# A change to a kernel

A Trainium2 kernel in Tile. Each change is traced through the code before it is run; then its result is given, and at the end why.

## The inputs

From the reference program:

~~~python
D_MODEL = 1024
BATCH = 1
SEQ = 256
DEPTH = 2
REL_BUCKETS = 32
REL_MAX_EXACT = 16
REL_MAX_DIST = 128
ATTN_HEADS = 8
GLA_HEADS = 4
GLA_DK = 64
GLA_DV = 128
GLA_RANK = 16
GLA_TAU = 16.0
GLA_CHUNK = 64
SWA_HEADS = ATTN_HEADS
SWA_KV_HEADS = 2
SWA_DH = 64
SWA_WINDOW = 128
MOBA_HEADS = ATTN_HEADS
MOBA_KV_HEADS = 2
MOBA_DH = 128
MOBA_BLOCK = 256
MOBA_TOPK = 3
MOBA_Q_CHUNK = 32
EPS = 1e-6
A_WIDTH = GLA_HEADS * GLA_DV
B_WIDTH = SWA_HEADS * SWA_DH
C_WIDTH = MOBA_HEADS * MOBA_DH
EVEN_WIDTH = A_WIDTH + B_WIDTH
EVEN_SPLITS = (GLA_HEADS * GLA_DK, GLA_HEADS * GLA_DK, A_WIDTH, GLA_RANK, A_WIDTH,
               B_WIDTH, SWA_KV_HEADS * SWA_DH, SWA_KV_HEADS * SWA_DH, B_WIDTH)
EVEN_COLS = 2832
ODD_SPLITS = (C_WIDTH, MOBA_KV_HEADS * MOBA_DH, MOBA_KV_HEADS * MOBA_DH, C_WIDTH)
ODD_COLS = 2560
N_EVEN = (DEPTH + 1) // 2
N_ODD = DEPTH // 2
PLE_DIM = 256
N_EVEN_2 = (DEPTH + 1) // 2
N_ODD_2 = DEPTH // 2
DA_HEADS = 4
DA_HEAD_DIM = 64
ROPE_THETA = 500000.0
def setup_inputs(seed=0):
    out = dict(first_inputs(seed))
    for name, value in second_inputs(seed + 1).items():
        if name != "x":
            out[name + "_2"] = value
    for name, value in third_inputs(seed + 2).items():
        if name != "x":
            out[name + "_3"] = value
    return out
def setup_inputs(seed=0):
    import zlib
    import numpy as np
    out = dict(_drawn_inputs(seed))
    spreads = {}
    factors = {'c_ln_b_2': 2.748,
     'attn_norm_g_3': 2.7,
     'mla_q_norm_g_3': 8.0,
     'mla_kv_norm_g_3': 8.0,
     'ffn_norm_g_3': 4.087,
     'final_norm_g_3': 2.979}
    for name, (base, spread) in spreads.items():
        noise = np.random.default_rng([zlib.crc32(name.encode()), seed]).standard_normal(out[name].shape)
        drawn = base * np.exp(spread * noise) if base else spread * noise
        out[name] = jnp.asarray(drawn.astype(out[name].dtype))
    for name, factor in factors.items():
        out[name] = (out[name] * factor).astype(out[name].dtype)
    return out
~~~

## The kernel

This version passes the check below. Parts that the changes do not touch are left out, as marked.

~~~python
import math
from contextlib import ExitStack, contextmanager
import numpy as np
import concourse.bass as bass
import concourse.tile as tile
from concourse import mybir
F32 = mybir.dt.float32
F32R = mybir.dt.float32r
I32 = mybir.dt.int32
U32 = mybir.dt.uint32
AF = mybir.ActivationFunctionType
ALU = mybir.AluOpType
# ... lines 13 to 15 left out
P = 128
D = 1024
NEG = -1.0e30
FF = 2816
NE = 8
EPS = 1e-6
# ... lines 22 to 97 left out
def constants():
# ... lines 99 to 127 left out
    pos = np.arange(272, dtype=f)
    inv = {n: np.power(f(10000.0), -np.arange(n, dtype=f) / f(n)).astype(f) for n in (32, 16)}
    def table(rows, dim, cname, sname, cfill):
        half = dim // 2
# ... lines 132 to 141 left out
    def perm(name, src, dst):
        m = np.zeros((P, P), f)
        m[src, dst] = 1
        put(name, m)
    e, dd = np.arange(32), np.arange(64)
    perm("swap32", p, p // 64 * 64 + (p % 64 + 32) % 64)
    perm("swapm", 64 + e, 64 + (e + 16) % 32)
# ... lines 149 to 154 stand in the diff
        s.tc, s.nc, s.A = tc, tc.nc, A
        pool = lambda name, bufs, **kw: ctx.enter_context(tc.tile_pool(name=name, bufs=bufs, **kw))
        nc = s.nc
        s.n = 0
        s.cp = pool("cp", 1)
# ... lines 160 to 166 stand in the diff
        x = A["x"].rearrange("(t p) d -> p t d", p=P)
        ck = s.cp.tile([P, C_W["ck"]], F32, name="ck")
        s.ct["ck"] = ck
        nc.sync.dma_start(ck[:, :P], A["ck"][:, :P])
        for t in range(2):
            nc.sync.dma_start(s.h[:, t], x[:, t])
        s.pk = s.cp.tile([P, PK_W], F32, name="pk")
        nc.sync.dma_start(s.pk, A["pk"])
# ... lines 175 to 181 stand in the diff
            s.b8 = pool("b8", b8) if b8 else None
            s.b4 = pool("b4", b4) if b4 else None
            s.b2 = pool("b2", b2) if b2 else None
# ... lines 185 to 190 stand in the diff
    def consts(s, g):
        s.ct[g] = s.one.tile([P, C_W[g]], F32, name=s.nm(g))
        s.nc.sync.dma_start(s.ct[g], s.A[g])
    def c(s, name):
        g, o, w = C_OFF[name]
        return s.ct[g][:, o:o + w]
    def p(s, name):
        o, w = PK_OFF[name]
        return s.pk[:, o:o + w]
    def nm(s, b):
        s.n += 1
        return f"{b}{s.n}"
    def t8(s, shape, dt=F32):
        return s.b8.tile(shape, dt, tag="b8", name=s.nm("b8_"))
    def t4(s, shape, dt=F32):
        return s.b4.tile(shape, dt, tag="b4", name=s.nm("b4_"))
    def t2(s, shape, dt=F32):
        return s.b2.tile(shape, dt, tag="b2", name=s.nm("b2_"))
    def t1(s, shape, dt=F32):
# ... lines 210 to 215 stand in the diff
        return s.ps("mm", shape)
    def acc(s, shape=(P, 512)):
        return s.ps("acc", shape)
    def x_pair(s, tag, shape):
        return tuple(s.xp.tile(shape, F32R, tag=f"{tag}{q}", name=s.nm(f"{tag}{q}_")) for q in "hl")
    def load(s, src, kper, n):
        m = kper * n
        raw = s.raws[s.nraw % len(s.raws)].tile([P, s.UE], F32, tag="raw", name=s.nm("raw"))
        s.nraw += 1
        s.nc.sync.dma_start(raw[:, :m].rearrange("p (k n) -> p k n", k=kper), src.rearrange("(k p) n -> p k n", p=P))
        return raw, kper, n
    def split(s, raw, kper, n, pad=0):
# ... lines 228 to 231 left out
        hi = s.his[i].tile([P, s.UE], F32R, tag="hi", name=s.nm("hi"))
        lo = s.los[i].tile([P, s.UE], F32R, tag="lo", name=s.nm("lo"))
# ... lines 234 to 242 left out
    def pieces(s, W, k0, kc, c0, n):
        kper = max(1, min(kc, s.UE // n))
        return [(k, W[(k0 + k) * P:(k0 + min(k + kper, kc)) * P, c0:c0 + n], min(kper, kc - k)) for k in range(0, kc, kper)]
    def units(s, W, k0, kc, c0, n, pre=()):
        for i, (k, src, kp) in enumerate(s.pieces(W, k0, kc, c0, n)):
            raw = pre[i] if i < len(pre) else s.load(src, kp, n)
# ... lines 249 to 256 left out
    def TS(s, W, kc, c0, n, xs, toks, outs, pre=()):
        xh, xl = xs
        for k, hi, lo in s.units(W, 0, kc, c0, n, pre):
            for i, o in enumerate(toks):
                s.mm3(outs[i], xh[:, k, o:o + P], xl[:, k, o:o + P], hi, lo, k == 0, k == kc - 1)
# ... lines 262 to 267 left out
    def WS(s, W, kc, c0, n, xs, nblk, tok0=0, ntok=256, tag="fil"):
        per = 2 if ntok <= 256 else 1
        banks = [s.ps(tag, [P, 2, 256] if per == 2 else [P, ntok]) for _ in range(-(-nblk // per))]
        blocks = [(banks[j // per][:, j % per] if per == 2 else banks[j], j * P, j // per) for j in range(nblk)]
        started = set()
        for k, hi, lo in s.units(W, 0, kc, c0, n):
            s.WS_mm(blocks, k, kc, hi, lo, xs, tok0, ntok, started)
        return banks
    def rsqrt(s, ms, n, rows=P):
        nc = s.nc
        y, t, hm = s.ts(n)[:rows], s.ts(n)[:rows], s.ts(n)[:rows]
        ti = s.ts(n, I32)[:rows]
# ... lines 280 to 299 stand in the diff
            nc.scalar.copy(hi, ps)
            nc.vector.tensor_tensor(out=lo, in0=ps, in1=hi.bitcast(F32), op=ALU.subtract)
        else:
            nc.scalar.activation(hi, ps, AF.Copy, scale=scale)
            nc.vector.scalar_tensor_tensor(lo, ps, scale, hi.bitcast(F32), op0=ALU.mult, op1=ALU.subtract)
# ... lines 305 to 322 stand in the diff
        ps = s.mm([P, 2, P])
        for t in range(2):
            nc.vector.tensor_scalar(dg[:, t], s.ident, r[:, t:t + 1], None, op0=ALU.mult)
        for t in range(2):
            nc.tensor.matmul(ps[:, t], lhsT=s.c("ones"), rhs=dg[:, t], start=(t == 0), stop=True, skip_group_check=True)
        nc.scalar.copy(rb, ps.rearrange("p a b -> p (a b)"))
        return rb
    def bc(s, rb, n=2):
        return rb[:, None, :].to_broadcast([P, n, rb.shape[1]])
    def bcast(s, name):
# ... lines 333 to 360 stand in the diff
        else:
            s.nc.vector.tensor_copy(out, ps)
    def probs(s, q, k, add, heads, ns, init, sink=None):
        nc = s.nc
        E = [s.t2([P, 2, n]) for n in ns]
        mx, neg, sm = s.ts(4), s.ts(4), s.ts(4)
# ... lines 367 to 384 left out
        if sink is not None:
            es = s.ts(4)
# ... lines 387 to 426 left out
    def head_norm_T(s, ops, gate, gain, Y, y0):
        nc = s.nc
        ssq, ms = s.ts(8), s.ts(8)
        for t in range(2):
            sq = s.t2([P, 4, 128])
# ... lines 432 to 436 left out
        for t in range(2):
            for hh in range(4):
                cs, rc = slice(hh * P, (hh + 1) * P), r[:, 4 * t + hh:4 * t + hh + 1]
# ... lines 440 to 451 left out
    def rel_tables(s, Bm, Bs):
# ... lines 453 to 456 left out
        ps = s.mm()
        nc.tensor.matmul(ps[:8, :384], lhsT=s.p("rel_bias")[:32, :8], rhs=s.c("bk_onehot")[:32], start=True, stop=True)
        rows = s.t2([8, 384])
# ... lines 460 to 463 left out
        rev = s.t8([P, 8, 256])
        nc.sync.dma_start(rev, bass.AP(tensor=a.tensor, offset=a.offset, ap=[[1, P], [384, 8], [1, 256]]))
        for i in range(4):
            ps = s.mm([P, 2, 256])
# ... lines 468 to 489 stand in the diff
        nc.vector.tensor_tensor(out=adT, in0=ad[:, :256], in1=rb, op=ALU.mult)
        sg = s.t4([P, 2, 512])
        for t in range(2):
            nc.scalar.activation(sg[:, t], ag[t], AF.Silu, scale=r[:, t:t + 1])
        z = s.mm([P, 2, 256])
        for j in range(2):
            nc.tensor.matmul(z[:, j], lhsT=s.p("w_up")[:, j * P:(j + 1) * P], rhs=adT, start=(j == 0), stop=True, skip_group_check=True)
        zb, az = s.t2([P, 2, 256]), s.t2([P, 2, 256])
# ... lines 498 to 500 left out
        nc.scalar.activation(az, az, AF.Exp, scale=-1.0)
# ... lines 502 to 511 left out
        nc.scalar.activation(eb, bsf, AF.Exp, scale=1.0 / 16)
        nc.scalar.activation(enb, bsf, AF.Exp, scale=-1.0 / 16)
        dlf = dl.rearrange("p a b -> p (a b)")
        nc.scalar.activation(dlf, dlf, AF.Exp, scale=1.0 / 16)
# ... lines 516 to 524 left out
        for par in range(2):
            rr = slice(par * 64, par * 64 + 64)
# ... lines 527 to 541 left out
        for k, hi, lo in s.units(W, 0, 8, 2064, 256):
# ... lines 543 to 552 left out
        kp = s.t4([P, 2, 2, 256])
# ... lines 554 to 566 left out
        for n in range(1, 4):
            t, c = (n - 1) // 2, (n - 1) % 2
            kv = s.mm([P, 2, 256])
            for j in range(2):
                rr = slice(c * 64, c * 64 + 64)
                nc.tensor.matmul(kv[:, j], lhsT=kdT[rr, 2 * t + j], rhs=av[rr, t, j * 256:(j + 1) * 256], start=(j == 0), stop=True, skip_group_check=True)
            for j in range(2):
                for a in range(2):
                    rr, cc = slice(a * 64, a * 64 + 64), slice(a * 128, a * 128 + 128)
# ... lines 576 to 596 left out
        Y = s.x_pair("Y", [P, 8, 256])
# ... lines 598 to 604 left out
        s.attn_T(lambda h_, t: qT[:, h_ // 2, t * P:(t + 1) * P],
                 lambda h_, n: kp[:, h_ // 4, h_ % 2, :n],
# ... lines 607 to 609 left out
        gT = s.t4([P, 4, 256])
        for i, b in enumerate(s.WS(W, 8, 2320, 512, X, 4)):
            nc.vector.tensor_tensor(out=gT[:, 2 * i:2 * i + 2], in0=b, in1=s.bc(rb), op=ALU.mult)
            nc.scalar.activation(gT[:, 2 * i:2 * i + 2], gT[:, 2 * i:2 * i + 2], AF.Silu)
# ... lines 614 to 626 stand in the diff
            for t in range(2):
                s.mm3(vp[:, t], X[0][:, k, t * P:(t + 1) * P], X[1][:, k, t * P:(t + 1) * P], hi[:, 256:], lo[:, 256:], k == 0 and t == 0, k == 7, True)
        rb = s.spread(r)
        kT, cv = s.t2([P, 2, 256]), s.t2([P, 2, 256])
        nc.vector.tensor_tensor(out=kT, in0=kps, in1=s.bc(rb), op=ALU.mult)
        for t in range(2):
            nc.scalar.activation(cv[:, t], vp[:, t], AF.Copy, scale=r[:, t:t + 1])
        qT = s.t8([P, 8, 256])
# ... lines 635 to 648 left out
        gT = s.t8([P, 8, 256])
        for pn in range(2):
            for i, b in enumerate(s.WS(W, 8, 1536 + pn * 512, 512, X, 4)):
                g = gT[:, pn * 4 + 2 * i:pn * 4 + 2 * i + 2]
                nc.vector.tensor_tensor(out=g, in0=b, in1=s.bc(rb), op=ALU.mult)
                nc.scalar.activation(g, g, AF.Silu)
        Y = s.x_pair("Y", [P, 8, 256])
        for i in range(4):
# ... lines 657 to 681 stand in the diff
                nc.vector.tensor_tensor(out=sl, in0=a[i], in1=s.bc(rb), op=ALU.mult)
                nc.scalar.activation(sl, sl, AF.Silu)
                nc.vector.tensor_tensor(out=hd, in0=b[i], in1=sl, op=ALU.mult)
                s.split_sb(hp[0][:, 2 * i:2 * i + 2], hp[1][:, 2 * i:2 * i + 2], hd)
            if pend is not None:
# ... lines 687 to 696 stand in the diff
        nc.sync.dma_start(pin, A["p_2"][i, 0].rearrange("(t p) d -> p t d", p=P))
        pT = [s.t2([P, 2, 256], F32R) for _ in range(2)]
        s.tok_to_T(pin, 2, None, pT, 0)
        for nb in range(2):
            o = [s.ps(tag), s.ps(tag)]
# ... lines 702 to 721 stand in the diff
        nc.sync.dma_start(pi_, s.A["positions_2"])
        pf = s.ts(2)
        nc.vector.tensor_copy(pf, pi_)
        ang, k, t, sn, cs = (s.t1([P, 16]) for _ in range(5))
# ... lines 726 to 736 left out
        nc.scalar.activation(t, ang, AF.Sin, scale=0.5)
        nc.vector.tensor_tensor(out=t, in0=t, in1=t, op=ALU.mult)
        nc.vector.tensor_scalar(cs, t, -2.0, 1.0, op0=ALU.mult, op1=ALU.add)
        return sn, cs
    def c0(s):
# ... lines 742 to 748 stand in the diff
        lp = s.p("lam")
        for i in range(2):
            nc.vector.scalar_tensor_tensor(lt, lp[:, 128 * i:128 * i + 64], 1.0, lp[:, 128 * i + 64:128 * i + 128],
                                           op0=ALU.mult, op1=ALU.mult, accum_out=lam[:, i:i + 1])
        nc.scalar.activation(lam, lam, AF.Exp)
        nc.vector.tensor_scalar(la, lam[:, 0:1], lam[:, 1:2], 0.8 - 0.6 * math.exp(-0.0), op0=ALU.subtract, op1=ALU.add)
        nc.vector.tensor_scalar(sub8, s.p("subln"), 0.8, None, op0=ALU.mult)
        qk = s.t8([P, 2, 2, 512])
# ... lines 757 to 781 left out
        kp = s.t8([P, 2, 4, 256])
        nc.gpsimd.memset(kp, 0.0)
        for i in range(2):
            for j in range(0, 4, 2):
# ... lines 786 to 791 left out
                else:
                    for c in range(2):
                        rr = slice(c * 64, c * 64 + 64)
# ... lines 795 to 812 left out
        Y = s.x_pair("Y", [P, 8, 256])
        s.head_norm_T([o.rearrange("p a b -> p (a b)") for o in ops], None, sub8, Y, 0)
        rb = s.spread(r)
# ... lines 816 to 821 left out
        for i, b in enumerate(s.WS(W, 8, 2560, 512, X, 4)):
            nc.vector.tensor_tensor(out=z[:, 2 * i:2 * i + 2, 2:], in0=b, in1=cg[:, 2 * i:2 * i + 2], op=ALU.mult)
        for i, b in enumerate(s.WS(W, 8, 1536, 512, X, 4)):
            nc.vector.tensor_tensor(out=bg[:, 2 * i:2 * i + 2], in0=b, in1=s.bc(rb), op=ALU.mult)
        cw = s.p("conv_w")
        for j in range(4):
            ca = s.t2([P, 256])
            nc.vector.tensor_scalar(ca, z[:, j, 2:258], cw[:, 3 * j + 2:3 * j + 3], None, op0=ALU.mult)
            for d in (1, 0):
# ... lines 831 to 860 stand in the diff
        vv, u = s.t8([P, 2, D]), s.t8([P, 2, D])
        su = s.ts(4)
        for pn in (2, 3, 0, 1):
            o = [s.ps(("acc", "fil")[pn % 2]) for _ in range(2)]
            s.TS(W, 8, pn * 512, 512, X, [0, P], o)
            for t in range(2):
                if pn >= 2:
                    nc.scalar.activation(vv[:, t, (pn - 2) * 512:(pn - 1) * 512], o[t], AF.Gelu, scale=r[:, t:t + 1],
                                         accum_out=su[:, 2 * t + pn - 2:2 * t + pn - 1])
# ... lines 870 to 875 left out
        mu, nmu, ssq, ms = s.ts(2), s.ts(2), s.ts(2), s.ts(2)
# ... lines 877 to 879 left out
        for t in range(2):
            junk = s.t4([P, D])
# ... lines 882 to 887 left out
        Y = s.x_pair("Y", [P, 8, 256])
        bs = s.p("b_s")
        for j in range(2):
            for t in range(2):
                ps = s.mm([P, 4, 128])
                for i in range(4):
                    gg = 4 * j + i
                    nc.tensor.matmul(ps[:, i], lhsT=wst[:, gg], rhs=vv[:, t, gg * P:(gg + 1) * P], start=(i == 0), stop=True, skip_group_check=True)
                for i in range(4):
                    gg = 4 * j + i
# ... lines 898 to 954 stand in the diff
        nc.tensor.matmul(pp[:, 1], lhsT=s.c("tris"), rhs=Am[:, 1], start=False, stop=True, skip_group_check=True)
        nc.tensor.matmul(pp[:, 2], lhsT=s.c("ones"), rhs=Am[:, 0], start=False, stop=False, skip_group_check=True)
        nc.tensor.matmul(pp[:, 2], lhsT=s.c("ones"), rhs=Am[:, 1], start=False, stop=True, skip_group_check=True)
        pos = mo([P, 2, 8])
        nc.vector.tensor_copy(pos, pp[:, 0:2])
# ... lines 960 to 992 stand in the diff
                for t in range(2):
                    nc.tensor.transpose(ps[:, c, t * P:(t + 1) * P], G[:, j + c, t * P:(t + 1) * P].bitcast(F32), s.ident)
            s.evac(j // 2, GT[:, j:j + 2], ps)
    def gather(s, N, G, e):
        nc = s.nc
        xg = s.t4([P, D])
        for nb in range(2):
            ps = s.mm()
            cs = slice(nb * 512, (nb + 1) * 512)
# ... lines 1002 to 1007 left out
        X = [s.t4([P, 8, 128], F32R) for _ in range(2)]
# ... lines 1009 to 1014 left out
    def expert(s, e, X, GT, gt, prev, mid):
        nc, A, h = s.nc, s.A, s.h
        w1, w3, w2 = A["moe_w1_2"][0, e], A["moe_w3_2"][0, e], A["moe_w2_2"][0, e]
        y = []
        pend = prev
# ... lines 1020 to 1026 left out
        def second(g0, nblk, hp):
# ... lines 1028 to 1036 left out
            for nb in range(2):
                cs = slice(nb * 512, (nb + 1) * 512)
                s.split_ps(Yp[0][:, cs], Yp[1][:, cs], y[nb], None)
            for nb in range(2):
                for t in range(2):
                    cs = slice(nb * 512, (nb + 1) * 512)
# ... lines 1043 to 1046 left out
        for g0 in range(0, FF // P, 4):
            nblk = min(4, FF // P - g0)
            n = nblk * P
            a, b = s.ps("ab"), s.ps("ab")
# ... lines 1051 to 1060 left out
            pend = (lambda nblk=nblk, hd=hd: turn(nblk, hd)), (lambda hp, g0=g0, nblk=nblk: second(g0, nblk, hp))
# ... lines 1062 to 1072 left out
    def attn3(s, q, k, V, Vm, add, Y, y0):
# ... lines 1074 to 1077 left out
        def second(j, got):
# ... lines 1079 to 1093 left out
            o2 = s.acc([P, 256])
# ... lines 1095 to 1103 left out
    def v_tiles(s, outs, r):
        nc = s.nc
        V, Vm = s.t4([P, 2, 512]), s.t2([P, 512])
        nc.gpsimd.memset(Vm, 0.0)
        nc.vector.tensor_copy(Vm[:16], outs[0][:16])
        for t in range(2):
            if r is None:
                s.evac(t, V[:, t], outs[1 + t])
            else:
                nc.scalar.activation(V[:, t], outs[1 + t], AF.Copy, scale=r[:, t:t + 1])
        return V, Vm
# ... lines 1115 to 1128 stand in the diff
        s.consts("c3")
        W = A["w_in_3"][0]
        c3 = s.c
        TOK = [0, 16, 144]
        mt = s.t4([16, D])
        nc.sync.dma_start(mt, A["meta_tokens_3"])
        mq, ssq, ms = s.t4([16, D]), s.ts(1), s.ts(1)
        nc.scalar.activation(mq, mt, AF.Square, accum_out=ssq[:16])
        nc.vector.tensor_scalar(ms[:16], ssq[:16], 1.0 / D, EPS, op0=ALU.mult, op1=ALU.add)
        rm = s.rsqrt(ms[:16], 1, 16)
        nc.vector.tensor_scalar(mt, mt, rm, None, op0=ALU.mult)
        mps = s.mm([P, 8, 16])
        for k in range(8):
# ... lines 1142 to 1148 stand in the diff
        nc.gpsimd.memset(rb[:, :16], 1.0)
        nc.gpsimd.tensor_copy(rb[:, 16:], rb0)
        for nme in ("cki", "ski", "c64", "s64", "cmc", "cms"):
            nc.gpsimd.tensor_tensor(out=c3(nme), in0=c3(nme), in1=rb, op=ALU.mult)
        Y = s.x_pair("Y", [P, 8, 256])
        kib = s.mm([P, 272])
        started = set()
        for k, hi, lo in s.units(W, 0, 8, 2408, 128):
# ... lines 1157 to 1162 left out
        for par in range(2):
            rr = slice(par * 64, par * 64 + 64)
# ... lines 1165 to 1174 left out
        cq = s.ps("acc", [P, 2, 256])
        ckv, krp = s.ps("fil", [P, 272]), s.ps("fil", [P, 272])
        st = [set(), set()]
        for k, hi, lo in s.units(W, 0, 8, 0, 448):
# ... lines 1179 to 1181 left out
        for t in range(2):
# ... lines 1183 to 1192 left out
            for it in range(8):
                m8 = s.ts(8)
# ... lines 1195 to 1207 left out
        nc.scalar.activation(ckg, ckg, AF.Copy, scale=s.p("mla_kv_norm"))
# ... lines 1209 to 1219 left out
        ms = s.ts(5)
# ... lines 1221 to 1251 left out
        (_, hi, lo), = s.units(A["w_ukv_3"][0], 0, 1, 0, 1024)
# ... lines 1253 to 1270 left out
        for jp in range(2):
            for j, b in enumerate(s.WS(W, 8, 928 + jp * 256, 256, X, 2, 0, 272)):
                o = s.rope_T(b[:, None, :], c3("c64"), c3("s64"), s.ident, c3("swap32"))
                for par in range(2):
                    rr = slice(par * 64, par * 64 + 64)
                    s.evac(par, kse[rr, par, 2 * jp + j], o[rr, 0])
        outs = [s.ps("fil"), s.ps("fil"), s.mm()]
        s.TS(W, 8, 1440, 512, X, TOK, outs)
# ... lines 1279 to 1293 stand in the diff
          "meta_tokens_3", "w_in_3", "w_uq_3", "w_ukv_3", "w_o_3", "w_gate_3", "w_up_3", "w_down_3")
def kernel(**inputs):
    import concourse.bacc as _bacc
    from concourse.bass_utils import run_bass_kernel_spmd as _run
    I = {k: np.asarray(v) for k, v in inputs.items()}
# ... lines 1299 to 1304 left out
    arrays, A = {}, {}
    for name, a in host.items():
        a = np.ascontiguousarray(a)
        arrays[f"in_{name}_dram"] = a
        A[name] = nc.dram_tensor(f"in_{name}_dram", a.shape, mybir.dt.from_np(a.dtype), kind="ExternalInput").ap()
    A["out"] = nc.dram_tensor("out_0_dram", (256, D), F32, kind="ExternalOutput").ap()
# ... lines 1311 to 1314 left out
~~~

## The check

Each version is built for the chip and then run in the instruction-level simulator with its race detector on. The run must end, and the outputs must be finite and agree with the reference within bounds. A version can fail by a data race, a semaphore race, a deadlock, NaN or inf, wrong values, a read of memory that it has not written, or a refusal by the build. The simulator fills memory that was never written with NaN and refuses most reads of bytes that still belong to an earlier tile. Tile gives a tile its slot at its first write; tiles of one tag take their slots in the order in which the code first writes them, while other ready work may be reordered; a deadlock over slots is found when the kernel is built. The race detector takes semaphore waits and drains, with what follows from them, as order. Queue order serves between TensorE's matmuls and transposes, except in the row-tile case below; on another engine it does not order a compute instruction's write after an earlier compute instruction's read, whatever the distance. It also counts as data races, when nothing orders them, two engines on one PSUM bank and 32-partition quadrant, reads included; two matmuls from different row tiles of one tiling mode into one bank and quadrant; and two Pool instructions in which different Q7 cores both read or both write the same 16 partitions, the cores being counted from each operand's start partition. A wait on an engine's compute instruction covers its earlier compute instructions. Most reads of SBUF or PSUM bytes last written under another tensor's name are refused, padding included.

## Change 1, to the kernel above

~~~diff
--- before.py
+++ after.py
@@ -149,6 +149,121 @@
     perm("idup", np.r_[56 + dd, 56 + dd], np.r_[dd, 64 + dd])
     perm("swapdup", np.r_[56 + dd, 56 + dd], np.r_[(dd + 32) % 64, 64 + (dd + 32) % 64])
     return C
+class NextX:
+    def __init__(s, k, g, row, tag, width, off):
+        s.k, s.row, s.off = k, row, off
+        s.pair = k.x_pair(tag, [P, 8, width])
+        s.ssq = k.ts(8)
+        if row is None:
+            s.g = g
+        else:
+            s.grow = k.bcast(row)
+            s.g = k.ts(8)
+            k.nc.vector.tensor_tensor(out=s.g, in0=k.p(row), in1=g, op=ALU.mult)
+    def half(s, i):
+        k, nc, h = s.k, s.k.nc, s.k.h
+        for cp in (2 * i, 2 * i + 1):
+            ps = k.mm([P, 2, 256])
+            for c in range(2):
+                for t in range(2):
+                    nc.tensor.transpose(ps[:, c, t * P:(t + 1) * P], h[:, t, (2 * cp + c) * P:(2 * cp + c + 1) * P], k.ident)
+            for c in range(2):
+                j = 2 * cp + c
+                k.split_ps(s.pair[0][:, j, s.off:s.off + 256], s.pair[1][:, j, s.off:s.off + 256], ps[:, c], s.g[:, j:j + 1])
+        cs = slice(512 * i, 512 * i + 512)
+        for t in range(2):
+            junk = k.t2([P, 512])
+            nc.scalar.activation(junk, h[:, t, cs], AF.Square, accum_out=s.ssq[:, 2 * i + t:2 * i + t + 1])
+            if s.row is not None:
+                junk = k.t2([P, 512])
+                nc.vector.tensor_tensor(out=junk, in0=h[:, t, cs], in1=s.grow[:, cs], op=ALU.mult)
+                nc.scalar.activation(junk, junk, AF.Square, accum_out=s.ssq[:, 4 + 2 * i + t:5 + 2 * i + t])
+    def end(s):
+        k, nc, h = s.k, s.k.nc, s.k.h
+        n = 2 if s.row is None else 4
+        sq = s.ssq[:, :2 * n].rearrange("p (a b c) -> p a b c", b=2, c=2)
+        m, ms = k.ts(n), k.ts(2)
+        mv = m.rearrange("p (a c) -> p a c", c=2)
+        nc.vector.tensor_tensor(out=mv, in0=sq[:, :, 0], in1=sq[:, :, 1], op=ALU.add)
+        nc.vector.tensor_scalar(ms, m[:, 0:2], 1.0 / D, EPS, op0=ALU.mult, op1=ALU.add)
+        s.r = r1 = k.rsqrt(ms, 2)
+        if s.row is None:
+            return
+        m2 = k.ts(2)
+        nc.vector.tensor_tensor(out=m2, in0=m[:, 2:4], in1=r1, op=ALU.mult)
+        nc.vector.tensor_tensor(out=m2, in0=m2, in1=r1, op=ALU.mult)
+        nc.vector.tensor_scalar(m2, m2, 1.0 / D, EPS, op0=ALU.mult, op1=ALU.add)
+        r2 = k.rsqrt(m2, 2)
+        s.r = k.ts(2)
+        nc.vector.tensor_tensor(out=s.r, in0=r1, in1=r2, op=ALU.mult)
+        for t in range(2):
+            nc.vector.scalar_tensor_tensor(h[:, t], h[:, t], r1[:, t:t + 1], s.grow, op0=ALU.mult, op1=ALU.mult)
+class Last:
+    def __init__(s, k):
+        s.k = k
+        s.ssq = k.ts(4)
+        s.grow = k.bcast("final_norm_g_3")
+    def half(s, i):
+        k, nc, h = s.k, s.k.nc, s.k.h
+        cs = slice(512 * i, 512 * i + 512)
+        for t in range(2):
+            junk = k.t2([P, 512])
+            nc.scalar.activation(junk, h[:, t, cs], AF.Square, accum_out=s.ssq[:, 2 * i + t:2 * i + t + 1])
+            nc.gpsimd.tensor_tensor(out=h[:, t, cs], in0=h[:, t, cs], in1=s.grow[:, cs], op=ALU.mult)
+    def end(s):
+        k, nc, h = s.k, s.k.nc, s.k.h
+        ms = k.ts(2)
+        nc.vector.tensor_tensor(out=ms, in0=s.ssq[:, 0:2], in1=s.ssq[:, 2:4], op=ALU.add)
+        nc.vector.tensor_scalar(ms, ms, 1.0 / D, EPS, op0=ALU.mult, op1=ALU.add)
+        r = k.rsqrt(ms, 2)
+        out = k.A["out"].rearrange("(t p) d -> p t d", p=P)
+        for i in range(2):
+            cs = slice(512 * i, 512 * i + 512)
+            for t in range(2):
+                if t == 0:
+                    nc.scalar.activation(h[:, t, cs], h[:, t, cs], AF.Copy, scale=r[:, t:t + 1])
+                else:
+                    nc.vector.tensor_scalar(h[:, t, cs], h[:, t, cs], r[:, t:t + 1], None, op0=ALU.mult)
+                nc.sync.dma_start(out[:, t, cs], h[:, t, cs])
+class RouterX:
+    def __init__(s, k):
+        s.k = k
+        s.xT = k.xp.tile([P, 8, 256], F32, tag="Xh", name=k.nm("xT"))
+        s.hg = k.xp.tile([P, 2, D], F32, tag="Xl", name=k.nm("hg"))
+        s.ssq = k.ts(4)
+        s.grow = k.bcast("ln_ffn1")
+        s.lg = k.mm([P, 2, 8])
+    def half(s, i):
+        k, nc, h = s.k, s.k.nc, s.k.h
+        g, rw = k.p("ln_ffn1"), k.p("router")
+        for cp in (2 * i, 2 * i + 1):
+            ps = k.mm([P, 2, 256])
+            for c in range(2):
+                for t in range(2):
+                    nc.tensor.transpose(ps[:, c, t * P:(t + 1) * P], h[:, t, (2 * cp + c) * P:(2 * cp + c + 1) * P], k.ident)
+            for c in range(2):
+                j = 2 * cp + c
+                if c == 0:
+                    nc.scalar.activation(s.xT[:, j], ps[:, c], AF.Copy, scale=g[:, j:j + 1])
+                else:
+                    nc.vector.tensor_scalar(s.xT[:, j], ps[:, c], g[:, j:j + 1], None, op0=ALU.mult)
+        for j in range(4 * i, 4 * i + 4):
+            for t in range(2):
+                nc.tensor.matmul(s.lg[:, t], lhsT=s.xT[:, j, t * P:(t + 1) * P], rhs=rw[:, 8 * j:8 * j + 8],
+                                 start=(j == 0 and t == 0), stop=(j == 7), skip_group_check=True)
+        cs = slice(512 * i, 512 * i + 512)
+        for t in range(2):
+            junk = k.t2([P, 512])
+            nc.scalar.activation(junk, h[:, t, cs], AF.Square, accum_out=s.ssq[:, 2 * i + t:2 * i + t + 1])
+            nc.gpsimd.tensor_tensor(out=s.hg[:, t, cs], in0=h[:, t, cs], in1=s.grow[:, cs], op=ALU.mult)
+    def end(s):
+        k, nc = s.k, s.k.nc
+        s.L = k.sm16()
+        nc.vector.tensor_copy(s.L, s.lg)
+        ms = k.ts(2)
+        nc.vector.tensor_tensor(out=ms, in0=s.ssq[:, 0:2], in1=s.ssq[:, 2:4], op=ALU.add)
+        nc.vector.tensor_scalar(ms, ms, 1.0 / D, EPS, op0=ALU.mult, op1=ALU.add)
+        s.r = k.rsqrt(ms, 2)
 class K:
     UE = 1056
     def __init__(s, ctx, tc, A):
@@ -160,7 +275,7 @@
         s.NR, s.NH = 8, 4
         s.wr, s.wh, s.wl = pool("wr", s.NR), pool("wh", s.NH), pool("wl", s.NH)
         s.xp = pool("xp", 1)
-        s.sm = pool("sm", 16)
+        s.sm = pool("sm", 48)
         s.dp = pool("dp", 1, space=DRAM)
         s.ct = {}
         s.h = s.cp.tile([P, 2, D], F32, name="h")
@@ -175,7 +290,7 @@
         nc.sync.dma_start(ck[:, P:], A["ck"][:, P:])
         s.ident = s.c("ident")
     @contextmanager
-    def phase(s, name, b8=0, b4=0, b2=0, raw=0, hl=0, ps=(("mm", 4), ("acc", 2), ("fil", 2)), extra=()):
+    def phase(s, name, b8=0, b4=0, b2=0, raw=0, hl=0, ring=None, ps=(("mm", 4), ("acc", 2), ("fil", 2)), extra=()):
         with ExitStack() as st:
             pool = lambda nm, bufs, **kw: st.enter_context(
                 s.tc.tile_pool(name=f"{name}_{nm}", bufs=bufs, reuse_waits="tile", **kw))
@@ -185,6 +300,8 @@
             s.one = pool("one", 1)
             mk = lambda base, n, nm, m: [base] * n + ([pool(nm, m)] * m if m else [])
             s.raws, s.his, s.los = mk(s.wr, s.NR, "xr", raw), mk(s.wh, s.NH, "xh", hl), mk(s.wl, s.NH, "xl", hl)
+            if ring is not None:
+                s.raws = s.raws + [ring[0]] * ring[1]
             s.nraw = s.nhl = 0
             s.psp = {t: pool(f"ps_{t}", n, space=PSUM) for t, n in ps}
             yield
@@ -210,6 +327,8 @@
         return s.one.tile(shape, dt, name=s.nm("one_"))
     def ts(s, n=8, dt=F32):
         return s.sm.tile([P, n], dt, tag="sm", name=s.nm("sm_"))
+    def sm16(s):
+        return s.cp.tile([P, 2, 8], F32, name=s.nm("cp_"))
     def ps(s, tag, shape=(P, 512)):
         return s.psp[tag].tile(list(shape), F32, tag=tag, name=s.nm(tag))
     def mm(s, shape=(P, 512)):
@@ -280,20 +399,13 @@
         nc.vector.tensor_scalar(ti, ms.bitcast(I32), 1, None, op0=ALU.logical_shift_right)
         nc.vector.tensor_scalar(y.bitcast(I32), ti, -1.0, 1597463007.0, op0=ALU.mult, op1=ALU.add)
         nc.vector.tensor_scalar(hm, ms, -0.5, None, op0=ALU.mult)
-        for _ in range(4):
+        for _ in range(3):
             nc.vector.tensor_tensor(out=t, in0=y, in1=y, op=ALU.mult)
             nc.vector.tensor_tensor(out=t, in0=t, in1=hm, op=ALU.mult)
             nc.vector.scalar_tensor_tensor(y, t, 1.5, y, op0=ALU.add, op1=ALU.mult)
         return y
-    def rstd(s, h):
-        nc = s.nc
-        ssq, ms = s.ts(2), s.ts(2)
-        junk = s.t4([P, D])
-        nc.scalar.activation(junk, h[:, 0], AF.Square, accum_out=ssq[:, 0:1])
-        junk = s.t4([P, D])
-        nc.vector.scalar_tensor_tensor(junk, h[:, 1], 1.0, h[:, 1], op0=ALU.mult, op1=ALU.mult, accum_out=ssq[:, 1:2])
-        nc.vector.tensor_scalar(ms, ssq, 1.0 / D, EPS, op0=ALU.mult, op1=ALU.add)
-        return s.rsqrt(ms, 2)
+    def next_x(s, g, row=None, tag="X", width=256, off=0):
+        return NextX(s, g, row, tag, width, off)
     def split_ps(s, hi, lo, ps, scale):
         nc = s.nc
         if scale is None:
@@ -305,18 +417,6 @@
     def split_sb(s, hi, lo, x):
         s.nc.scalar.copy(hi, x)
         s.nc.gpsimd.tensor_tensor(out=lo, in0=x, in1=hi.bitcast(F32), op=ALU.subtract)
-    def to_X(s, h, g, width=256, off=0):
-        nc = s.nc
-        xh, xl = s.x_pair("X", [P, 8, width])
-        for cp in range(4):
-            ps = s.mm([P, 2, 256])
-            for c in range(2):
-                for t in range(2):
-                    nc.tensor.transpose(ps[:, c, t * P:(t + 1) * P], h[:, t, (2 * cp + c) * P:(2 * cp + c + 1) * P], s.ident)
-            for c in range(2):
-                k = 2 * cp + c
-                s.split_ps(xh[:, k, off:off + 256], xl[:, k, off:off + 256], ps[:, c], g[:, k:k + 1])
-        return xh, xl
     def spread(s, r):
         nc = s.nc
         dg, rb = s.t1([P, 2, P]), s.t1([P, 256])
@@ -333,28 +433,15 @@
         t = s.t4([P, D])
         s.nc.sync.dma_start(t, s.A[name].to_broadcast([P, D]))
         return t
-    def scale_rows(s, out, h, r, g):
-        for t in range(2):
-            s.nc.vector.scalar_tensor_tensor(out[:, t], h[:, t], r[:, t:t + 1], g, op0=ALU.mult, op1=ALU.mult)
-    def two_norms(s, h, gname, gcol, gain, width=256, off=0):
-        nc = s.nc
-        g = s.bcast(gname)
-        gg = s.ts(8)
-        nc.vector.tensor_tensor(out=gg, in0=s.p(gcol), in1=s.p(gain), op=ALU.mult)
-        X = s.to_X(h, gg, width, off)
-        r1 = s.rstd(h)
-        s.scale_rows(h, h, r1, g)
-        r2 = s.rstd(h)
-        r = s.ts(2)
-        nc.vector.tensor_tensor(out=r, in0=r1, in1=r2, op=ALU.mult)
-        return X, r
-    def out_proj(s, W, ys, h):
+    def out_proj(s, W, ys, h, nx, tags=("acc", "fil")):
         for nb in range(2):
-            o = [s.ps(("acc", "fil")[nb]) for _ in range(2)]
+            o = [s.ps(tags[nb]) for _ in range(2)]
             s.TS(W, 8, nb * 512, 512, ys, [0, P], o)
-            for t in range(2):
-                cs = slice(nb * 512, (nb + 1) * 512)
+            cs = slice(nb * 512, (nb + 1) * 512)
+            for t in range(2):
                 s.nc.vector.tensor_tensor(out=h[:, t, cs], in0=o[t], in1=h[:, t, cs], op=ALU.add)
+            nx.half(nb)
+        nx.end()
     def evac(s, i, out, ps):
         if i % 2 == 0:
             s.nc.scalar.copy(out, ps)
@@ -468,22 +555,29 @@
             nc.tensor.matmul(ps, lhsT=s.c("flip"), rhs=rev[:, 2 * i:2 * i + 2], start=True, stop=True)
             s.evac(i, Bm[:, 2 * i:2 * i + 2], ps)
         nc.gpsimd.tensor_tensor(out=Bs, in0=Bm, in1=s.c("wmask")[:, None, :].to_broadcast([P, 8, 256]), op=ALU.add)
+    def first_x(s, *a, **kw):
+        if getattr(s, "x", None) is None:
+            s.x = s.next_x(*a, **kw)
+            s.x.half(0)
+            s.x.half(1)
+            s.x.end()
     def block1(s):
-        with s.phase("b1", b8=5, b4=6, b2=12):
+        with s.phase("b1", b8=5, b4=6, b2=11):
+            s.first_x(s.p("norm_gain0"))
             s.even()
             s.odd()
     def even(s):
         nc, A = s.nc, s.A
         h = s.h
         W = A["w_in_even"][0]
-        X = s.to_X(h, s.p("norm_gain0"))
+        X = s.x.pair
         ad = s.mm()
         ag = [s.acc(), s.acc()]
         for k, hi, lo in s.units(W, 0, 8, 1024, 528):
             s.mm3(ad[:, :256], hi[:, :P], lo[:, :P], X[0][:, k], X[1][:, k], k == 0, k == 7)
             for t in range(2):
                 s.mm3(ag[t], X[0][:, k, t * P:(t + 1) * P], X[1][:, k, t * P:(t + 1) * P], hi[:, 16:], lo[:, 16:], k == 0, k == 7)
-        r = s.rstd(h)
+        r = s.x.r
         rb = s.spread(r)
         s.consts("ce")
         adT = s.t2([P, 256])
@@ -614,13 +708,13 @@
         for j in range(4):
             nc.vector.tensor_tensor(out=oT[:, j], in0=oT[:, j], in1=gT[:, j], op=ALU.mult)
             s.split_sb(Y[0][:, 4 + j], Y[1][:, 4 + j], oT[:, j])
-        s.out_proj(A["w_out_even"][0], Y, h)
+        s.x = s.next_x(s.p("norm_gain1"))
+        s.out_proj(A["w_out_even"][0], Y, h, s.x)
     def odd(s):
         nc, A = s.nc, s.A
         h = s.h
         W = A["w_in_odd"][0]
-        X = s.to_X(h, s.p("norm_gain1"))
-        r = s.rstd(h)
+        X, r = s.x.pair, s.x.r
         kps, vp = s.mm([P, 2, 256]), s.acc([P, 2, 256])
         for k, hi, lo in s.units(W, 0, 8, 1024, 512):
             s.WS_mm([(kps[:, 0], 0, 0), (kps[:, 1], P, 0)], k, 8, hi, lo, X, 0, 256, set([0]) if k else set())
@@ -657,25 +751,33 @@
             cs = slice(2 * i, 2 * i + 2)
             nc.vector.tensor_tensor(out=oT[:, cs], in0=oT[:, cs], in1=gT[:, cs], op=ALU.mult)
             s.split_sb(Y[0][:, cs], Y[1][:, cs], oT[:, cs])
-        s.out_proj(A["w_out_odd"][0], Y, h)
-    def ffn(s, X, r, rb, w1, w3, w2, h):
+        s.x = s.next_x(s.p("ln_mix0"), "final_gain")
+        s.out_proj(A["w_out_odd"][0], Y, h, s.x)
+    def ffn(s, x, w1, w3, w2, h, nx):
         nc = s.nc
         o = [[s.acc(), s.acc()] for _ in range(2)]
-        pend = None
-        last = FF // P - 1
+        pend = rb = None
+        nblocks = FF // P
+        groups = [(0, 2)] + [(g, 4) for g in range(2, nblocks, 4)]
         def second(g0, nblk, hp):
-            end = g0 + nblk - 1 == last
+            end = g0 + nblk == nblocks
             us = s.units(w2, g0, nblk, 0, D)
             for group in ([list(us)] if end else [[u] for u in us]):
                 for nb in range(2):
+                    cs = slice(nb * 512, (nb + 1) * 512)
                     for k, hi, lo in group:
                         for t in range(2):
                             s.mm3(o[t][nb], hp[0][:, k, t * P:(t + 1) * P], hp[1][:, k, t * P:(t + 1) * P],
-                                  hi[:, nb * 512:(nb + 1) * 512], lo[:, nb * 512:(nb + 1) * 512], g0 + k == 0, g0 + k == last)
-        for g0 in range(0, FF // P, 4):
-            nblk = min(4, FF // P - g0)
-            a = s.WS(w1, 8, g0 * P, nblk * P, X, nblk, tag="mm")
-            b = s.WS(w3, 8, g0 * P, nblk * P, X, nblk, tag="mm")
+                                  hi[:, cs], lo[:, cs], g0 + k == 0, g0 + k == nblocks - 1)
+                    if end:
+                        for t in range(2):
+                            nc.vector.scalar_tensor_tensor(h[:, t, cs], o[t][nb], x.r[:, t:t + 1], h[:, t, cs], op0=ALU.mult, op1=ALU.add)
+                        nx.half(nb)
+        for g0, nblk in groups:
+            a = s.WS(w1, 8, g0 * P, nblk * P, x.pair, nblk, tag="mm")
+            if rb is None:
+                rb = s.spread(x.r)
+            b = s.WS(w3, 8, g0 * P, nblk * P, x.pair, nblk, tag="mm")
             hp = [s.t4([P, 4, 256], F32R) for _ in range(2)]
             for i in range(nblk // 2):
                 sl, hd = s.t2([P, 2, 256]), s.t2([P, 2, 256])
@@ -687,10 +789,7 @@
                 second(*pend)
             pend = (g0, nblk, hp)
         second(*pend)
-        for nb in range(2):
-            for t in range(2):
-                cs = slice(nb * 512, (nb + 1) * 512)
-                nc.vector.scalar_tensor_tensor(h[:, t, cs], o[t][nb], r[:, t:t + 1], h[:, t, cs], op0=ALU.mult, op1=ALU.add)
+        nx.end()
     def ple_pre(s, i, pp, tag):
         nc, A = s.nc, s.A
         pin = s.t2([P, 2, 256])
@@ -702,20 +801,20 @@
             s.TS(A["ple_proj_2"][i], 2, nb * 512, 512, pT, [0, P], o)
             for t in range(2):
                 s.evac(t, pp[:, t, nb * 512:(nb + 1) * 512], o[t])
-    def ple(s, i, pp):
+    def ple(s, i, x, pp, nx, pre=((), ())):
         nc, A = s.nc, s.A
         h = s.h
-        X = s.to_X(h, s.p(f"ln_ple{i}"))
-        r = s.rstd(h)
         for nb in range(2):
             o = [s.acc(), s.acc()]
-            s.TS(A["ple_gate_2"][i], 8, nb * 512, 512, X, [0, P], o)
+            s.TS(A["ple_gate_2"][i], 8, nb * 512, 512, x.pair, [0, P], o, pre[nb])
             cs = slice(nb * 512, (nb + 1) * 512)
             for t in range(2):
                 g = s.t2([P, 512])
-                nc.scalar.activation(g, o[t], AF.Sigmoid, scale=r[:, t:t + 1])
+                nc.scalar.activation(g, o[t], AF.Sigmoid, scale=x.r[:, t:t + 1])
                 nc.vector.tensor_tensor(out=g, in0=g, in1=pp[:, t, cs], op=ALU.mult)
                 nc.vector.tensor_tensor(out=h[:, t, cs], in0=h[:, t, cs], in1=g, op=ALU.add)
+            nx.half(nb)
+        nx.end()
     def trig(s):
         nc = s.nc
         pi_ = s.t1([P, 2], I32)
@@ -742,7 +841,8 @@
         nc, A = s.nc, s.A
         h = s.h
         W = A["a_w_in_2"][0]
-        X, r = s.two_norms(h, "final_gain", "final_gain", "ln_mix0")
+        s.first_x(s.p("ln_mix0"), "final_gain")
+        X, r = s.x.pair, s.x.r
         sn, cs = s.trig()
         lam, la, sub8 = s.ts(2), s.t1([P, 1]), s.t1([P, 1])
         lt = s.t2([P, 64])
@@ -831,30 +931,32 @@
                 nc.vector.scalar_tensor_tensor(ca, z[:, j, d:d + 256], cw[:, 3 * j + d:3 * j + d + 1], ca, op0=ALU.mult, op1=ALU.add)
             nc.vector.tensor_tensor(out=ca, in0=ca, in1=bg[:, j], op=ALU.mult)
             s.split_sb(Y[0][:, 4 + j], Y[1][:, 4 + j], ca)
-        s.out_proj(A["a_w_out_2"][0], Y, h)
+        s.x = s.next_x(s.p("ln_ffn0"))
+        s.out_proj(A["a_w_out_2"][0], Y, h, s.x)
     def block2a(s):
         with s.phase("c0", b8=2, b4=7, b2=12, raw=2, hl=1):
             s.c0()
         with s.phase("ffn0", b8=1, b4=6, b2=8, raw=5, hl=2, ps=(("mm", 4), ("acc", 4))):
-            X = s.to_X(s.h, s.p("ln_ffn0"))
-            r = s.rstd(s.h)
-            rb = s.spread(r)
-            s.ffn(X, r, rb, s.A["ffn_w1_2"][0], s.A["ffn_w3_2"][0], s.A["ffn_w2_2"][0], s.h)
+            nx = s.next_x(s.p("ln_ple0"), tag="Y")
+            s.ffn(s.x, s.A["ffn_w1_2"][0], s.A["ffn_w3_2"][0], s.A["ffn_w2_2"][0], s.h, nx)
             pp = s.t8([P, 2, D])
             s.ple_pre(0, pp, "mm")
-            s.ple(0, pp)
+            s.x = s.next_x(s.p("ln_mix1"))
+            s.ple(0, nx, pp, s.x)
     def block2b(s):
-        with s.phase("gm", b8=2, b4=4, b2=4, raw=4, hl=2):
-            s.gm()
-        with s.phase("moe", b8=3, b4=8, b2=6, raw=2, hl=0, ps=(("mm", 2), ("ab", 4), ("acc", 2))):
-            pp = s.t8([P, 2, D])
-            s.moe(lambda: s.ple_pre(1, pp, "acc"))
-            s.ple(1, pp)
+        with s.tc.tile_pool(name="b2b_xr", bufs=9) as ring:
+            with s.phase("gm", b8=2, b4=4, b2=4, hl=1, ring=(ring, 9)):
+                s.gm()
+            with s.phase("moe", b8=1, b4=8, b2=6, ring=(ring, 9), ps=(("mm", 2), ("ab", 4), ("acc", 2))):
+                pp = s.t8([P, 2, D])
+                nx, pre = s.moe(lambda: s.ple_pre(1, pp, "acc"))
+                s.x = s.next_x(s.p("attn_norm"), "final_norm_2", width=272, off=16)
+                s.ple(1, nx, pp, s.x, pre)
     def gm(s):
         nc, A = s.nc, s.A
         h = s.h
-        X = s.to_X(h, s.p("ln_mix1"))
-        r = s.rstd(h)
+        s.first_x(s.p("ln_mix1"))
+        X, r = s.x.pair, s.x.r
         s.consts("cg")
         W = A["c_w_in_2"][0]
         wst = s.t1([P, 8, 128])
@@ -898,57 +1000,24 @@
                     uu = u[:, t, gg * P:(gg + 1) * P]
                     nc.vector.scalar_tensor_tensor(uu, ps[:, i], bs[:, gg:gg + 1], uu, op0=ALU.add, op1=ALU.mult)
         s.tok_to_T(u, 8, None, Y, 0)
-        s.out_proj(A["c_w_out_2"][0], Y, h)
+        s.x = RouterX(s)
+        s.out_proj(A["c_w_out_2"][0], Y, h, s.x)
     def moe(s, filler):
         nc, A, tc = s.nc, s.A, s.tc
         h = s.h
         s.consts("cm")
         mo = lambda shape, dt=F32: s.t1(shape, dt)
-        xT = s.t8([P, 8, 256])
-        g = s.bcast("ln_ffn1")
-        lg = s.mm()
-        for j in range(0, 8, 2):
-            ps = s.ps("ab", [P, 2, 256])
-            for c in range(2):
-                for t in range(2):
-                    nc.tensor.transpose(ps[:, c, t * P:(t + 1) * P], h[:, t, (j + c) * P:(j + c + 1) * P], s.ident)
-            for c in range(2):
-                k = j + c
-                if c == 0:
-                    nc.scalar.activation(xT[:, k], ps[:, c], AF.Copy, scale=s.p("ln_ffn1")[:, k:k + 1])
-                else:
-                    nc.vector.tensor_scalar(xT[:, k], ps[:, c], s.p("ln_ffn1")[:, k:k + 1], None, op0=ALU.mult)
-        rw = s.p("router")
-        for k in range(8):
-            nc.tensor.matmul(lg[:8, :256], lhsT=rw[:, 8 * k:8 * k + 8], rhs=xT[:, k], start=(k == 0), stop=(k == 7))
-        rr = s.rstd(h)
-        lT = s.t2([8, 256])
-        nc.vector.tensor_copy(lT, lg[:8, :256])
-        lp = s.mm([P, 2, 8])
-        for t in range(2):
-            nc.tensor.transpose(lp[:, t], lT[:, t * P:(t + 1) * P], s.ident[:8, :8])
-        L = mo([P, 2, 8])
-        for t in range(2):
-            nc.vector.tensor_scalar(L[:, t], lp[:, t], rr[:, t:t + 1], None, op0=ALU.mult)
+        L, rr, hg = s.x.L, s.x.r, s.x.hg
         m8, ix, ixf = mo([P, 2, 8]), mo([P, 2, 8], U32), mo([P, 2, 8])
-        o1, Am, gt = mo([P, 2, 8]), mo([P, 2, 8]), mo([P, 2, 8])
+        o1, o2, Am, gt = (mo([P, 2, 8]) for _ in range(4))
         for t in range(2):
             nc.vector.max(m8[:, t], L[:, t])
             nc.vector.max_index(ix[:, t], m8[:, t], L[:, t])
         nc.vector.tensor_copy(ixf, ix)
         for t in range(2):
             nc.vector.tensor_scalar(o1[:, t], s.c("iota8"), ixf[:, t, 0:1], None, op0=ALU.is_equal)
-            nc.vector.tensor_scalar(Am[:, t], s.c("iota8"), ixf[:, t, 1:2], None, op0=ALU.is_equal)
-        d, e, rc = s.ts(2), s.ts(2), s.ts(2)
-        nc.vector.tensor_tensor(out=d, in0=m8[:, :, 1], in1=m8[:, :, 0], op=ALU.subtract)
-        nc.scalar.activation(e, d, AF.Exp)
-        nc.vector.tensor_scalar(rc, e, 1.0, None, op0=ALU.add)
-        nc.vector.reciprocal(rc, rc)
-        nc.vector.tensor_tensor(out=e, in0=e, in1=rc, op=ALU.mult)
-        for t in range(2):
-            nc.vector.tensor_scalar(gt[:, t], o1[:, t], rc[:, t:t + 1], None, op0=ALU.mult)
-            nc.vector.scalar_tensor_tensor(gt[:, t], Am[:, t], e[:, t:t + 1], gt[:, t], op0=ALU.mult, op1=ALU.add)
-            nc.vector.tensor_tensor(out=Am[:, t], in0=Am[:, t], in1=o1[:, t], op=ALU.add)
+            nc.vector.tensor_scalar(o2[:, t], s.c("iota8"), ixf[:, t, 1:2], None, op0=ALU.is_equal)
+        nc.vector.tensor_tensor(out=Am, in0=o1, in1=o2, op=ALU.add)
         pp = s.mm([P, 3, 8])
         nc.tensor.matmul(pp[:, 0], lhsT=s.c("tris"), rhs=Am[:, 0], start=True, stop=True, skip_group_check=True)
         nc.tensor.matmul(pp[:, 1], lhsT=s.c("ones"), rhs=Am[:, 0], start=False, stop=False, skip_group_check=True)
@@ -960,33 +1029,56 @@
         cf, ci = s.ts(1), mo([P, 1], I32)
         nc.vector.tensor_reduce(cf, pp[:, 2], axis=AX.X, op=ALU.max)
         nc.vector.tensor_copy(ci, cf)
-        filler()
-        hn = s.t8([P, 2, D])
-        s.scale_rows(hn, h, rr, g)
         N = [a.rearrange("p a b -> p (a b)").rearrange("p (t d) -> p t d", t=2) for a in s.x_pair("Y", [P, 8, 256])]
         for t in range(2):
-            s.split_sb(N[0][:, t], N[1][:, t], hn[:, t])
+            s.split_ps(N[0][:, t], N[1][:, t], hg[:, t], rr[:, t:t + 1])
         G, GT = s.x_pair("X", [P, 8, 256])
-        s.experts(N, G, GT, pos, Am, gt)
+        d, e, rc = s.ts(2), s.ts(2), s.ts(2)
+        nc.vector.tensor_tensor(out=d, in0=m8[:, :, 1], in1=m8[:, :, 0], op=ALU.subtract)
+        nc.vector.tensor_tensor(out=d, in0=d, in1=rr, op=ALU.mult)
+        nc.scalar.activation(e, d, AF.Exp)
+        nc.vector.tensor_scalar(rc, e, 1.0, None, op0=ALU.add)
+        nc.vector.reciprocal(rc, rc)
+        nc.vector.tensor_tensor(out=e, in0=e, in1=rc, op=ALU.mult)
+        for t in range(2):
+            nc.vector.tensor_scalar(gt[:, t], o1[:, t], rc[:, t:t + 1], None, op0=ALU.mult)
+            nc.vector.scalar_tensor_tensor(gt[:, t], o2[:, t], e[:, t:t + 1], gt[:, t], op0=ALU.mult, op1=ALU.add)
+        s.experts(N, G, GT, pos, Am, gt, filler)
+        w = A["ple_gate_2"][1]
+        raws, s.raws = s.raws, [s.wr]
+        pre = [[s.load(src, kp, 512) for _, src, kp in s.pieces(w, 0, 8, nb * 512, 512)] for nb in range(2)]
         cnt = nc.values_load(ci[0:1, 0:1], min_val=0, max_val=256)
+        s.raws = raws[-1:]
         with tc.If(cnt > P):
             nc.vector.tensor_scalar(pos, pos, -128.0, None, op0=ALU.add)
             s.experts(N, G, GT, pos, Am, gt)
-    def experts(s, N, G, GT, pos, Am, gt):
-        s.onehots(G, GT, pos, Am)
+        s.raws = raws
+        nx = s.next_x(s.p("ln_ple1"), tag="Y")
+        nx.half(0)
+        nx.half(1)
+        nx.end()
+        return nx, pre
+    def experts(s, N, G, GT, pos, Am, gt, filler=None):
+        s.onehots(G, pos, Am, range(1))
         xg = s.gather(N, G, 0)
+        s.onehots(G, pos, Am, range(1, NE))
+        s.turn_onehots(G, GT)
+        if filler is not None:
+            filler()
         pend = None
         for e in range(NE):
             nxt = []
             pend = s.expert(e, xg, GT, gt, pend, (lambda e=e: nxt.append(s.gather(N, G, e + 1))) if e + 1 < NE else None)
             xg = nxt[0] if nxt else None
         pend[1](pend[0]())
-    def onehots(s, G, GT, pos, Am):
-        nc = s.nc
-        for e in range(NE):
+    def onehots(s, G, pos, Am, es):
+        nc = s.nc
+        for e in es:
             for t in range(2):
                 nc.vector.tensor_scalar(G[:, e, t * P:(t + 1) * P], s.c("iota128"), pos[:, t, e:e + 1], Am[:, t, e:e + 1],
                                         op0=ALU.is_equal, op1=ALU.mult)
+    def turn_onehots(s, G, GT):
+        nc = s.nc
         for j in range(0, NE, 2):
             ps = s.mm([P, 2, 256])
             for c in range(2):
@@ -1115,14 +1207,8 @@
     def block3(s):
         with s.phase("b3", b8=3, b4=5, b2=11):
             s.mix3()
-        with s.phase("ffn3", b4=6, b2=8, raw=6, hl=3, ps=(("mm", 4), ("acc", 4))):
-            X = s.to_X(s.h, s.p("ffn_norm"))
-            r = s.rstd(s.h)
-            rb = s.spread(r)
-            s.ffn(X, r, rb, s.A["w_gate_3"][0], s.A["w_up_3"][0], s.A["w_down_3"][0], s.h)
-            g = s.bcast("final_norm_g_3")
-            r = s.rstd(s.h)
-            s.scale_rows(s.h, s.h, r, g)
+        with s.phase("ffn3", b4=6, b2=8, raw=5, hl=3, ps=(("mm", 4), ("acc", 4))):
+            s.ffn(s.x, s.A["w_gate_3"][0], s.A["w_up_3"][0], s.A["w_down_3"][0], s.h, Last(s))
     def mix3(s):
         nc, A = s.nc, s.A
         h = s.h
@@ -1142,7 +1228,8 @@
             nc.tensor.transpose(mps[:, k], mt[:, k * P:(k + 1) * P], s.ident[:16, :16])
         mg = s.t2([P, 8, 16])
         nc.vector.tensor_tensor(out=mg, in0=mps, in1=s.p("attn_norm")[:, :, None].to_broadcast([P, 8, 16]), op=ALU.mult)
-        X, r = s.two_norms(h, "final_norm_2", "final_norm_2", "attn_norm", 272, 16)
+        s.first_x(s.p("attn_norm"), "final_norm_2", width=272, off=16)
+        X, r = s.x.pair, s.x.r
         s.split_sb(X[0][:, :, 0:16], X[1][:, :, 0:16], mg)
         rb0 = s.spread(r)
         rb = s.t1([P, 272])
@@ -1279,15 +1366,13 @@
         V, Vm = s.v_tiles(outs, r)
         s.attn3(lambda h_, t: qs[:, h_ // 2, t * P:(t + 1) * P], lambda h_, n: kse[:, h_ % 2, h_ // 2, :n], V, Vm,
                 lambda h_, t: am[t], Y, 4)
-        s.out_proj(A["w_o_3"][0], Y, h)
+        s.x = s.next_x(s.p("ffn_norm"))
+        s.out_proj(A["w_o_3"][0], Y, h, s.x)
 def build(tc, A, phases):
     with ExitStack() as ctx:
         k = K(ctx, tc, A)
         for ph in phases:
             getattr(k, ph)()
-        out = A["out"].rearrange("(t p) d -> p t d", p=P)
-        for t in range(2):
-            tc.nc.sync.dma_start(out[:, t], k.h[:, t])
 PHASES = ("block1", "block2a", "block2b", "block3")
 DIRECT = ("w_in_even", "w_out_even", "w_in_odd", "w_out_odd", "p_2", "a_w_in_2", "a_w_out_2", "ffn_w1_2", "ffn_w3_2",
           "ffn_w2_2", "c_w_in_2", "c_w_out_2", "moe_w1_2", "moe_w3_2", "moe_w2_2", "ple_gate_2", "ple_proj_2",
~~~

### Trace

1. Hunks in order.
- `NextX`, `Last`, `RouterX` (new): fold transposes (`mm` PSUM), square sums (`sm`, `b2` junk) and gain rows (`b4` through `bcast`) into `half`/`end`. `RouterX` holds `xT` (tag Xh), `hg` (tag Xl), `lg` (`mm`). `Last` stores the output.
- `sm` 16 to 48 slots; `phase` gains `ring`; `sm16` in `cp`.
- `rsqrt` 4 to 3 Newton steps; `rstd`, `to_X`, `scale_rows`, `two_norms` removed.
- `out_proj`, `ffn`, `ple` call `nx.half(nb)` after each column half, then `nx.end()`.
- `block1`: b2 12 to 11, `first_x`; `even`, `odd`, `c0`, `gm`, `mix3` take `s.x`.
- `ffn`: groups (0,2),(2,4)…(18,4); `spread` moves between the `a` and `b` products.
- `block2a`/`block2b`: tag "Y" for the ple input, 9-slot ring, moe b8 3 to 1.
- `moe`: router from `RouterX`, gates moved, `pre` loads before the `If`, `onehots` split.
- `block3`, `build`: raw 6 to 5, final store removed.

2. `ffn` PSUM slots: `("mm", 4), ("acc", 4)`. In `WS`, `per = 2`, so 4 blocks take 2 banks. Group (0,2): `a` 1 bank, `spread` 1, `b` 1, total 3. Groups of four: `a` 2 plus `b` 2, exactly 4; `spread` runs once only. 2816/128 = 22 blocks; last group g0 = 18, 18+4 = 22, so `end` is true there alone, and `g0 + k == 21` is the stop flag. `nx.half` in the final `second` takes `mm` slots after the last `a`, `b` have been read. No cycle.

3. Is each half of `h` final when `nx.half(nb)` reads it? `half(i)` transposes cp = 2i, 2i+1, chunks j = 4i..4i+3, columns 512i..512i+511, the same `cs` just updated. In `ffn`, `o[t][nb]` has received all k of the `list(us)` group before the evacuation. `ssq` column 2i+t; `rearrange("p (a b c)", b=2, c=2)` gives b = i, c = t, a = plain or gained; columns 4+2i+t match a = 1. All 2n columns are written before `end`.

4. Double norm. Old r2 used h' = h·r1·g; mean(h'²) = r1²·Σ(h·g)²/D, which is `m2`. `s.g` = p(row)·gain equals the old `gg`. `h` is rescaled in `end`, after both halves were transposed from unscaled `h`. Values agree.

5. Tags with `xp` bufs 1. In `even`, the next Xh/Xl are first written in `half(0)` of `out_proj`, whose matmuls read only Y; old X is last read by the `gT` products. In ffn0, `nx` uses "Y", last read in c0's `out_proj`. In `ple(0, nx, pp, s.x)` the matmuls read Y, and new X waits only for ffn's w1/w3 products. In `moe`, `G, GT = x_pair("X")` replace `xT` and `hg`: `xT` is last read in gm, `hg` by `split_ps` into N, written ahead of `turn_onehots`. `nx` "Y" follows the `If`, after N's last gather. Each old tile can be released without the new one.

6. `RouterX.lg` accumulation. `lg` [P,2,8] is one bank; only j = 0, t = 0 has start. The Trainium skill, PSUM — Partial Sum Buffer, allows this: later groups on disjoint columns find cleared bits and overwrite. t = 1, j = 0 overwrites columns 8..15; j ≥ 1 adds. `lg` holds its own slot of 4 `mm`, so no transpose clears its bits; 3 slots rotate. `s.L` is copied to `cp` inside the gm phase, both sides [P,2,8].

7. PSUM readers in `RouterX.half`: `ps[:, 0]` by ScalarE, `ps[:, 1]` by VectorE, one bank. Do they overlap? Both read one tile, and Tile serializes same-bank pairs of different engines within a tensor. `split_ps` has a true dependence through `hi`.

8. Router values. `L` is now unscaled; rr > 0 keeps the top-2 order, and `d` is multiplied by `rr`, shapes [P,2]. `hg` = h·grow scaled by `rr` in `split_ps` equals the old `hn`. `xT` as fp32 lhsT against the fp32 router slice: K = 128, M = 128, N = 8, legal.

9. `sm` lifetimes. A long-lived `r` holds one slot while 47 rotate; tripling the pool relieves pressure. `s.g`, `ssq` are written before their reads. Widths stay at 8 or less.

10. `b4` holders. ffn3: `Last.grow` holds 1 of 6; `hp` of the pending and current group take 4, total 5. gm: grow in 4 slots after `junk` is done. moe: grow loaded after the experts. `odd`: grow 1 of 6 at the end. b8 = 1 in moe holds only `pp` in the printed code, since `xT` and `hn` left. b2 = 11 in b1: the peak count lies in omitted lines.

11. `pre` across the `If`. `kper` = min(8, 1056//512) = 2, so 4 pieces per half, 8 loads into `wr`, which has 8 slots. All are held until `ple`. Inside the `If`, `s.raws = raws[-1:]` is the ring alone, so no load there waits on `wr`. `raws` restored after; `ple` uses `pre` for all 8 pieces and loads nothing. The moved `filler` writes `pp` before the `If`; the inner call has none. Earlier `wr` tiles are released by their splits in the first expert pass.

12. Space in gm and moe. Ring: 9 × 4224 = 38016 bytes. gm before: raw 4 + hl 2+2 = 8 units; now 9 + 2 = 11, up 12672. moe before: b8 24 KiB + 2 units (8448) = 33024; now 8192 + 38016 = 46208, up 13184. `sm` adds 1 KiB. Persistent: wr/wh/wl 16 × 4224 = 67584, xp 2 × 8704 + 2 × 8192 = 33792, h 8192, about 107 KiB plus `ck`, `pk`. moe: 45 + 32 + 12 = 89 KiB, sum about 196 KiB. c0: 16 + 28 + 24 + 16.5 = 84.5 KiB plus its one-pool; ffn0: 8 + 24 + 16 + 37 = 85; b1: 40 + 24 + 22 = 86 plus `ce`. moe is about 3 KiB above those, against about 208 usable. `C_W`, `PK_W` are omitted, so the total cannot be formed.

13. Width 272 pair. Columns 16..271 are written in the moe phase, 0..15 by `split_sb` in `mix3` under the same tile before the products read them.

14. `Last`. Square reads `h[:, t, cs]` before the Pool multiply overwrites it; Tile orders that write after the read across engines. Pool operands all start at partition 0, SBUF only. The result h·g·r is stored in four DMAs covering [P,2,1024].

15. `rsqrt`: initial error 3.4e-2, then 1.7e-3, 4.6e-6, 3e-11: below fp32 rounding after three steps.

16. Weighing. No printed line yields a certain fault. The riskiest new access is the eight `pre` tiles held over the `If`, closed by `s.raws = raws[-1:]`. Residual risks are moe SBUF space and b2 = 11. A pass is expected.

Verdict before the run: it passes the check (chance of passing: 66 in 100).

### Result

The version passed the check.

## Why change 1 passed

A near version deadlocked:

~~~text
DeadlockException: Deadlock detected!
Tile raw3237_14563 (needed by I-14490, BassTileConditionalBlock from kernel.py::1051) is waiting for a slot of tag 'raw' of pool 'b2b_xr' (bufs=9); only 3 of that tag's slots are held (by raw3221_14470, raw3222_14472, raw3223_14474), but this control-flow block can't start until as many are free as its body uses.
Tile raw5375_22709 (needed by I-22710, InstDMACopy from kernel.py::344) is waiting for a slot of tag 'raw' of pool 'wr' (bufs=8); all of that tag's slots are held by raw3216_14460, raw3217_14462, raw3218_14464, raw3219_14466, raw3220_14468, raw5356_22598, raw5369_22649, raw5372_22679.
[cut]
~~~

From that version to this one:

~~~diff
--- before.py
+++ after.py
@@ -1046,7 +1046,8 @@
         s.experts(N, G, GT, pos, Am, gt, filler)
         w = A["ple_gate_2"][1]
+        raws, s.raws = s.raws, [s.wr]
         pre = [[s.load(src, kp, 512) for _, src, kp in s.pieces(w, 0, 8, nb * 512, 512)] for nb in range(2)]
         cnt = nc.values_load(ci[0:1, 0:1], min_val=0, max_val=256)
-        raws, s.raws = s.raws, s.raws[-1:]
+        s.raws = raws[-1:]
         with tc.If(cnt > P):
             nc.vector.tensor_scalar(pos, pos, -128.0, None, op0=ALU.add)
~~~

The most fragile place is the set of `pre` tiles in `moe`, loaded before `tc.If(cnt > P)` and read only in `ple`, after the block. `kper` = min(8, 1056 // 512) = 2 gives 4 pieces per half, 8 tiles in all.

The deciding rule comes from the message, for tag 'raw' of pool 'b2b_xr': this control-flow block can't start until as many of that tag's slots are free as its body's loads use.

In the near version the loads ran with the mixed `s.raws` list, 8 entries of `wr` and 9 of the ring. The message shows three ring slots held by raw3221, raw3222 and raw3223, and five `wr` holders numbered raw3216 to raw3220. Five plus three is 8, so these are likely the `pre` tiles. The body draws every load from `b2b_xr`, so it likely needs all 9 slots, while only 6 were free. The three holders are released by the splits in `ple`, whose `hi` and `lo` tiles come after the block's in the order of their tags: a cycle. The second line, raw5375 waiting on `wr`, is likely a consequence.

Here `raws, s.raws = s.raws, [s.wr]` sends all 8 tiles to `wr` (8 slots), and `s.raws = raws[-1:]` keeps the body on the ring. No prefetched tile occupies the pool that the block's loads use. Chip behaviour: not run.

The trace in hindsight. Step 11 decided it: 8 loads into the 8 slots of `wr`, body on the ring alone. It closed on `s.raws = raws[-1:]`, which the near version had in effect too; the protecting line is `[s.wr]`, and the need for a free ring was not stated.

Step 12's terms stand: in ffn0, raw 5 plus hl 2+2 is 9 units, 38016 bytes, 37.1 KiB. Its "about 3 KiB above those" is loose: with the one-pools left out, moe's 89.1 KiB is 3.1 above b1, 4.0 above ffn0 and 4.4 above c0.

Steps 10 and 12 rested on left-out lines; the pass settles b2 = 11 and the moe space.

To carry over. When tiles are prefetched before a `tc.If` and read after it, work out which pool each one lands in, and check that none holds a slot of a tag the body needs free at entry.
